# A change to a kernel

A Trainium2 kernel in Tile. Each change is traced through the code before it is run; then its result is given, and at the end why.

## The inputs

From the reference program:

~~~python
D_MODEL = 1024
BATCH = 1
SEQ = 256
DEPTH = 1
N_MEM = 256
EPS = 1e-6
NEG = -1e30
A_HEADS = 16
A_HEAD_DIM = 64
A_WIDTH = A_HEADS * A_HEAD_DIM
MOBA_BLOCK = 256
MOBA_TOPK = 3
MOBA_Q_CHUNK = 32
ROPE_THETA = 10000.0
B_HEADS = 8
B_KEY_DIM = 128
B_VAL_DIM = D_MODEL // B_HEADS
B_KEY_WIDTH = B_HEADS * B_KEY_DIM
B_VAL_WIDTH = B_HEADS * B_VAL_DIM
HGRN_CHUNK = 64
X_HEADS = 4
X_HEAD_DIM = D_MODEL // X_HEADS
FFN_HIDDEN = ((8 * D_MODEL + 3 * 256 - 1) // (3 * 256)) * 256
IN_WIDTHS = (A_WIDTH, A_WIDTH, A_WIDTH, B_KEY_WIDTH, B_KEY_WIDTH, B_VAL_WIDTH, B_VAL_WIDTH, D_MODEL, D_MODEL)
IN_WIDTH = A_WIDTH * 3 + B_KEY_WIDTH * 2 + B_VAL_WIDTH * 2 + D_MODEL * 2
DEPTH_2 = 2
N_MIXERS = 4
HEAD_DIM = 64
Q_BLOCK = 128
D_FF = 2816
NEG_2 = -1e30
FORCE = 1e9
NSA_HQ = 16
NSA_HKV = 4
CMP_BLOCK = 32
CMP_STRIDE = 16
CMP_HIDDEN = 256
SEL_BLOCK = 64
SEL_TOPK = 16
NSA_WINDOW = 512
NSA_IN = NSA_HQ * HEAD_DIM + 6 * NSA_HKV * HEAD_DIM + 3 * NSA_HQ
DIFF_H = 8
GDN_H = 8
def setup_inputs(seed=0):
    out = dict(first_inputs(seed))
    for name, value in second_inputs(seed + 1).items():
        if name != "x":
            out[name + "_2"] = value
    return out
def setup_inputs(seed=0):
    import zlib
    import numpy as np
    out = dict(_drawn_inputs(seed))
    spreads = {}
    factors = {'norm_mix_g': 3.833,
     'hgrn_norm_g': 5.602,
     'norm_x_g': 8.0,
     'norm_mem_g': 8.0,
     'norm_ffn_g': 2.885,
     'ffn1_norm_2': 4.095,
     'mix_norm_2': 2.791,
     'ffn2_norm_2': 5.061,
     'nsa_q_norm_2': 8.0,
     'nsa_k_norm_2': 8.0,
     'nsa_cmp_pos_2': 7.91,
     'diff_q_norm_2': 5.183,
     'diff_k_norm_2': 6.27,
     'diff_subln_2': 6.478}
    for name, (base, spread) in spreads.items():
        noise = np.random.default_rng([zlib.crc32(name.encode()), seed]).standard_normal(out[name].shape)
        drawn = base * np.exp(spread * noise) if base else spread * noise
        out[name] = __import__('jax').numpy.asarray(drawn.astype(out[name].dtype))
    for name, factor in factors.items():
        out[name] = (out[name] * factor).astype(out[name].dtype)
    return out
~~~

## The kernel

This version passes the check below. Parts that the changes do not touch are left out, as marked.

~~~python
# ... lines 1 to 6 stand in the diff
from concourse import mybir
from concourse._compat import with_exitstack
F32 = mybir.dt.float32
F32R = mybir.dt.float32r
I32 = mybir.dt.int32
I8 = mybir.dt.int8
# ... lines 13 to 15 left out
P = 128
S = 256
D = 1024
EPS = 1e-6
BIG = 3.0e38
LAM_INIT = 0.8 - 0.6 * math.exp(-0.3)
HG_LEVELS = (64, 32, 16, 8, 4, 2, 1)
def shape_constants():
# ... lines 24 to 28 left out
        same = (j // (2 * h)) == (t // (2 * h))
# ... lines 30 to 39 left out
    for tt, st in ((0, 0), (1, 0), (1, 1)):
        d = (tt * P + rows) - (st * P + np.arange(P)[None, :])
        blocks.append(np.where(d >= 0, d.astype(np.float64), 1e30))
    ndist = -np.concatenate(blocks, 1).astype(np.float32)
# ... lines 44 to 47 left out
    for tt in range(2):
        dc = (tt * P + np.arange(P))[:, None] - (16 * np.arange(15) + 31)[None, :]
# ... lines 50 to 56 left out
    ident = np.eye(P, dtype=np.float32)
# ... lines 58 to 60 left out
def split_terms(value, bits, n):
    out = []
    for k in range(n):
# ... lines 64 to 68 left out
        out.append(c)
        value -= c
    return out
@with_exitstack
def tile_kernel(ctx: ExitStack, tc: tile.TileContext, A, out):
    nc = tc.nc
# ... lines 75 to 87 stand in the diff
        return ctx.enter_context(tc.tile_pool(name=name, bufs=bufs, **kw))
    cpool = pool("consts")
    rawp = pool("raw")
    splitp = pool("split")
    bigp = pool("big")
# ... lines 93 to 100 left out
    def big(shape, dt=F32, s="big"):
        return bigp.tile(shape, dt, name=nm(s), tag="B", bufs=NBIG)
    class Feat:
        def __init__(self, s, dt=F32):
            self.s, self.dt, self.t = s, dt, {}
        def tile(self, i):
            if i not in self.t:
                self.t[i] = big([P, 4, S], self.dt, self.s)
# ... lines 109 to 111 left out
        def pair(self, c):
            return self.tile(c // 4)[:, c % 4:c % 4 + 2, :].rearrange("p c t -> p (c t)")
    class Tok:
        def __init__(self, s, dt=F32):
            self.s, self.dt, self.t = s, dt, {}
        def tile(self, i):
            if i not in self.t:
                self.t[i] = big([P, 2, 512], self.dt, self.s)
            return self.t[i]
        def __call__(self, tt, a, n):
# ... lines 122 to 129 stand in the diff
    def tn(shape, s, bufs=4, dt=F32):
        return tiny.tile(shape, dt, name=nm(s), tag=s, bufs=bufs)
# ... lines 132 to 138 stand in the diff
    xsrc = A["x"][0].rearrange("(t p) d -> p t d", p=P)
    ident = cpool.tile([P, P], F32, name="ident")
    small = cpool.tile([P, 80], F32, name="small")
    gr0 = cpool.tile([8, P], F32, name="gr0")
    pos_i = cpool.tile([P, 2], I32, name="pos_i")
    nc.scalar.dma_start(ident, A["c_ident"])
    nc.scalar.dma_start(gr0, A["norm_mix_g"][0].rearrange("(c p) -> c p", p=P))
    nc.sync.dma_start(x[:, :, 0:256], xsrc[:, :, 0:256])
    nc.gpsimd.dma_start(pos_i, A["positions"][0].rearrange("(t p) -> p t", p=P))
    nc.gpsimd.dma_start(small, A["c_small"])
# ... lines 149 to 153 left out
    GC = {"norm_mix_g": 192}
    def gc(name, k=0):
        c = GC[name] + k
        return gcol[:, c:c + 1]
# ... lines 158 to 179 left out
    def transpose_gains():
        tp = bank("gt")
# ... lines 182 to 187 left out
        V.tensor_scalar(yi, ms.bitcast(I32), 1, None, op0=ALU.logical_shift_right)
        V.tensor_scalar(yi, yi, -1.0, float(0x5F3759DF), op0=ALU.mult, op1=ALU.add)
        y = yi.bitcast(F32)
        for _ in range(3):
# ... lines 192 to 197 left out
    def sumsq_half(src, tt, n, ss, pin=lambda ins: ins):
        j = wk([P, 512], "sq", 2)
        pin(SC.activation(j, src(tt, n * 512, 512), AF.Square, accum_out=ss[:, 2 * tt + n:2 * tt + n + 1]))
    def finish_rstd(ss, k=None):
        ms = tn([P, 2], "ms", 4)
        V.tensor_reduce(ms, ss.rearrange("p (t n) -> p t n", n=2), AX.X, ALU.add)
        V.tensor_scalar(ms, ms, 1.0 / D, EPS, op0=ALU.mult, op1=ALU.add)
        r = rsqrt(ms, 2)
        k = tn([P, 2], "rstd", 8) if k is None else k
        V.tensor_copy(k, r)
        return k
    pending = []
    hold = [0]
    def defer(fn, age=1):
        pending.append([age, fn])
    def tick():
# ... lines 214 to 220 stand in the diff
    def now(fn, age=0):
        fn(lambda ins: ins)
    def transposed_pair(src, c0, hi, lo, g, when=now, age=2):
        def f(pin):
            tp = bank("xt")
            for cc in range(2):
                for tt in range(2):
                    pin(T.transpose(tp[:, cc * 256 + tt * P:cc * 256 + (tt + 1) * P],
                                    src(tt, (c0 + cc) * P, P), ident))
            if g is None:
                split_evac(tp, hi.pair(c0), lo.pair(c0))
            else:
                for cc in range(2):
                    c = c0 + cc
                    src_ps = tp[:, cc * 256:(cc + 1) * 256]
                    SC.activation(hi(c), src_ps, AF.Copy, scale=g(c))
                    V.scalar_tensor_tensor(lo(c), src_ps, g(c), f32(hi(c)), op0=ALU.mult, op1=ALU.subtract)
        when(f, age)
# ... lines 239 to 241 left out
    def split_evac(ps, hi, lo):
        SC.activation(hi, ps, AF.Copy)
        V.tensor_tensor(lo, ps, f32(hi), ALU.subtract)
# ... lines 245 to 267 left out
    def proj(xT, w, nchunks, evac, lead=False, rows=None, pre=None, final=False):
        hi, lo = xT
        kc = w.shape[0] // P
        rows = rows or rows_of(w)
        units = [(k, min(4, kc - k)) for k in range(0, kc, 4)]
        def products(o, c, tt, h, l):
# ... lines 274 to 280 stand in the diff
            T.matmul(o, b, h, start=False, stop=(c == kc - 1))
        groups = [[n] for n in range(len(nchunks))]
        if lead and len(nchunks) > 1:
            groups = [[0, 1]] + groups[2:]
        for grp in groups:
# ... lines 286 to 289 left out
            for k0, nk in units:
                for n in grp:
                    early = (pre or {}).pop((k0, n), None)
# ... lines 293 to 310 left out
                    if k0 + nk == kc:
                        for tt in range(2):
                            for c, h, l in parts:
                                products(ps[n, tt][:, :wd], c, tt, h, l)
                            evac(n, tt, ps[n, tt])
                    yield
    def unit(g):
        while next(g, None) == "part":
            pass
    def run(*gens):
        for g in gens:
            for _ in g:
                pass
    def weave(main, fill, rate=None, at=()):
        acc = 0.0
        for i, _ in enumerate(main):
            acc += at.count(i + 1) if rate is None else rate
            while acc >= 1.0:
                unit(fill)
# ... lines 330 to 341 stand in the diff
        res = {}
        ss = tn([P, 4], "ss", 4)
        def evac(n, tt, ps):
            xs = x[:, tt, n * 512:(n + 1) * 512]
            V.scalar_tensor_tensor(xs, ps, alpha, xs, op0=ALU.mult, op1=ALU.add)
            if g is None:
                nc.sync.dma_start(out[0, tt * P:(tt + 1) * P, n * 512:(n + 1) * 512], xs)
                return
            if tt == 1:
                if "x" not in res:
                    res["x"] = new_xT(s)
                transposed_half(xa, n, res["x"][0], res["x"][1], g, defer)
                if n == 1:
                    res["r"] = tn([P, 2], "rstd", 8)
                def f(pin):
                    for t2 in range(2):
                        sumsq_half(xa, t2, n, ss)
                    if n == 1:
                        finish_rstd(ss, res["r"])
                defer(f)
        return proj(xT, w, cols(0, D), evac, lead, rows, final=g is None), res
# ... lines 363 to 365 left out
    def ffn(xT, rs, w_in, w_out, alpha, g, s):
# ... lines 367 to 370 left out
        def evac(n, tt, ps):
            s_ = wk([P, 256], "silu", 2)
            SC.activation(s_, ps[:, 0:256], AF.Silu, scale=rs[:, tt:tt + 1])
            h = wk([P, 256], "hid", 6)
            V.scalar_tensor_tensor(h, ps[:, 256:512], rs[:, tt:tt + 1], s_, op0=ALU.mult, op1=ALU.mult)
            hs[n, tt] = h
            if tt == 1:
                def f(pin):
                    tp = bank("ht")
                    for cc in range(2):
                        for t2 in range(2):
                            pin(T.transpose(tp[:, cc * 256 + t2 * P:cc * 256 + (t2 + 1) * P],
                                            hs[n, t2][:, cc * P:(cc + 1) * P], ident))
                    split_evac(tp, hh.pair(2 * n), hl.pair(2 * n))
                defer(f)
        run(proj((xT[0], xT[1]), w_in,
                 [[(n * 256, 256), (nF + n * 256, 256)] for n in range(nF // 256)], evac, lead=True))
        return finish(residual((hh, hl), w_out, alpha, g, s, lead=False))
    def to_T(src, blocks, dst, scale=None, age=2):
        def part(b):
            def f(pin):
                tp = bank("tT")
# ... lines 393 to 399 left out
    def segment_norm(ps2, rs, nseg, extra=None):
        w = nseg * 64
        ss = tn([P, 2, nseg], "sseg", 3)
        for tt in range(2):
            sq = wk([P, 512], "sq", 2)
            SC.activation(sq[:, :w], ps2[tt], AF.Square, scale=rs[:, tt:tt + 1])
            V.tensor_reduce(ss[:, tt, :], sq[:, :w].rearrange("p (s w) -> p s w", w=64), AX.X, ALU.add)
        sf = ss.rearrange("p t s -> p (t s)")
        V.tensor_scalar(sf, sf, 1.0 / 64, EPS, op0=ALU.mult, op1=ALU.add)
        r = rsqrt(sf, 2 * nseg).rearrange("p (t s) -> p t s", t=2)
        for tt in range(2):
            if extra is None:
                V.tensor_scalar(r[:, tt, :], r[:, tt, :], rs[:, tt:tt + 1], None, op0=ALU.mult)
            else:
                V.scalar_tensor_tensor(r[:, tt, :], r[:, tt, :], rs[:, tt:tt + 1], extra, op0=ALU.mult, op1=ALU.mult)
        return r
# ... lines 416 to 450 stand in the diff
    def evac_copy(dst, src):
        flip[0] ^= 1
        if flip[0]:
            SC.activation(dst, src, AF.Copy)
        else:
# ... lines 456 to 468 stand in the diff
    nc.sync.dma_start(x[:, :, 512:1024], xsrc[:, :, 512:1024])
    xT1 = xT1h, xT1l = new_xT("x1")
    g1 = lambda c: gc("norm_mix_g", c)
    tp = bank("gt")
    T.transpose(tp[:, 0:8], gr0, ident[:8, :8])
    V.tensor_copy(gcol[:, 192:200], tp[:, 0:8])
    transposed_half(xa, 0, xT1h, xT1l, g1)
    evac_1 = []
    qkv = proj(xT1, w_in, [[(c, 512)] for c in (2048, 2560, 0, 1024, 512, 1536)], lambda *a: evac_1[0](*a), lead=True,
               pre=pre)
    unit(qkv)
    transposed_half(xa, 1, xT1h, xT1l, g1)
    unit(qkv)
    ss1 = tn([P, 4], "ss", 4)
    for n in range(2):
        for tt in range(2):
# ... lines 485 to 489 left out
    for tt in range(2):
# ... lines 491 to 495 left out
        V.tensor_scalar(kk, kk, MAGIC, MAGIC, op0=ALU.add, op1=ALU.subtract)
# ... lines 497 to 500 left out
    cs = wk([P, 2, 32], "cs", 1)
    SC.activation(sn, ang, AF.Sin)
    SC.activation(cs, ang, AF.Sin, scale=0.5)
# ... lines 504 to 506 left out
    for tt in range(2):
# ... lines 508 to 510 left out
    qTa, kTa, va = Feat("qTa"), Feat("kTa"), Tok("va")
    roped = {}
    def evac_qkv(n, tt, ps):
# ... lines 514 to 516 left out
        kind, half = n % 2, n // 2 - 1
# ... lines 518 to 527 left out
        if tt == 1:
            dst = (qTa, kTa)[kind]
            c0 = 4 * half
# ... lines 531 to 533 left out
    ndist = cpool.tile([P, 384], F32, name="ndist")
# ... lines 535 to 548 left out
    for _ in range(4):
        unit(qkv)
    causal = cpool.tile([P, 384], F32, name="causal")
# ... lines 552 to 554 left out
    SC.activation(lbl[0], lbl[0], AF.Tanh, scale=0.5)
    V.tensor_scalar(lc, lbl[0], -0.25, 0.25, op0=ALU.mult, op1=ALU.add)
    late(SC.activation(seg, st0, AF.Copy))
    late(SC.activation(seg1, st1, AF.Copy))
    late(V.tensor_copy(sel, st2))
    for _ in range(2):
        unit(qkv)
    transpose_gains()
    gx = cpool.tile([P, 16], F32, name="gx")
    for i in range(3):
        V.tensor_tensor(gx[:, i:i + 1], gc("nsa_q"), gc("nsa_k", i), ALU.mult)
    V.tensor_tensor(gx[:, 3:4], gc("diff_q"), gc("diff_k"), ALU.mult)
    V.tensor_scalar(gx[:, 4:5], gc("diff_subln_2"), 1.0 - LAM_INIT, None, op0=ALU.mult)
    V.tensor_tensor(gx[:, 8:16], gcol[:, GC["final_norm_g"]:GC["final_norm_g"] + 8],
                    gcol[:, GC["ffn1_norm_2"]:GC["ffn1_norm_2"] + 8], ALU.mult)
    flush()
    oTah, oTal = new_xT("oa")
    def attn_a():
# ... lines 573 to 595 stand in the diff
    for a in amats:
        G.memset(a, 0.0)
    ssb = tn([P, 2, 8], "ssb", 1)
    yTh, yTl = new_xT("yb")
    ga = Tok("ga")
    def silu_tanh(ps, tt, dst):
        th = wk([P, 512], "th", 2)
        SC.activation(th, ps, AF.Tanh, scale=rsh[:, tt:tt + 1])
        z = wk([P, 512], "zz", 2)
        SC.activation(z, ps, AF.Copy, scale=rs1[:, tt:tt + 1])
        V.scalar_tensor_tensor(dst, th, 1.0, z, op0=ALU.add, op1=ALU.mult)
    def evac_gate(g):
        def f(n, tt, ps):
            SC.activation(g(tt, n * 512, 512), ps, AF.Tanh, scale=rsh[:, tt:tt + 1])
# ... lines 610 to 612 left out
        V.scalar_tensor_tensor(g, g, 1.0, ps, op0=ALU.add, op1=ALU.mult)
    class Hgrn:
# ... lines 615 to 651 left out
        def evac_q(self, _, tt, ps):
# ... lines 653 to 655 left out
            if tt == 1:
                to_T(lambda i, t2: self.tok["q", t2][:, i * P:(i + 1) * P], 4,
                     lambda b: self.qT[:, b:b + 2, :].rearrange("p c t -> p (c t)"),
                     scale=0.5 * 128 ** -0.5)
# ... lines 660 to 663 left out
        def head(self, hh_):
            hd = 4 * self.n + hh_
            cs_ = slice(hh_ * P, (hh_ + 1) * P)
            qT, kT = self.qT[:, hh_, :], self.kT[:, hh_, :]
# ... lines 668 to 717 left out
            yield
        def finish(self):
            n = self.n
            ms = tn([P, 2, 4], "msd", 2)
            V.tensor_scalar(ms, ssb[:, :, 4 * n:4 * n + 4], 1.0 / P, EPS, op0=ALU.mult, op1=ALU.add)
            rb = rsqrt(ms.rearrange("p t h -> p (t h)"), 8)
            V.tensor_scalar(rb, rb, 0.5, None, op0=ALU.mult)
            for tt in range(2):
                yv = self.og[:, tt, :].rearrange("p (h v) -> p h v", v=P)
                V.tensor_tensor(yv, yv, rb[:, tt * 4:tt * 4 + 4, None].to_broadcast([P, 4, P]), ALU.mult)
            transposed_half(lambda tt, a, w: self.og[:, tt, a % 512:a % 512 + w], n, yTh, yTl,
                            lambda c: gc("hgrn_norm_g", c))
    hg0 = Hgrn(0)
# ... lines 731 to 737 stand in the diff
        yield from proj(xT1, w_in, cols(7168, 8192), evac_gate(ga))
        yield from proj((oTah, oTal), A["w_br_attn"][0], cols(0, D), evac_ya)
        yield from hg1.project()
    weave(hg0.heads(), fill0(), 1.25)
    flush()
    mem = Tok("mem")
    msrc = A["mem"][0].rearrange("(t p) d -> p t d", p=P)
    for n in range(2):
        nc.gpsimd.dma_start(mem.tile(n), msrc[:, :, n * 512:(n + 1) * 512])
    mTh, mTl, rsm = load_norm_T(mem, lambda c: gc("norm_mem_g", c), "mT")
    kTm, vm = Feat("kTm"), Tok("vm")
    def evac_kv(n, tt, ps):
        if n >= 2:
            SC.activation(vm(tt, (n - 2) * 512, 512), ps, AF.Copy, scale=rsm[:, tt:tt + 1])
            return
        kt = wk([P, 512], "tok", 4)
        SC.activation(kt, ps, AF.Copy, scale=rsm[:, tt:tt + 1])
# ... lines 755 to 762 left out
        for _ in range(4):
# ... lines 764 to 769 left out
        V.scalar_tensor_tensor(g, g, 1.0, ps, op0=ALU.add, op1=ALU.mult)
# ... lines 771 to 790 left out
    def attn_x():
        for h in range(4):
# ... lines 793 to 797 left out
            nb = tn([P, 2], "nb", 6)
            V.tensor_reduce(nb, ps.rearrange("p (t m) -> p t m", t=2), AX.X, ALU.max, negate=True)
            p = wk([P, 2, S], "px", 2)
            sm = tn([P, 2], "sum", 6)
            for tt in range(2):
                SC.activation(p[:, tt, :], ps[:, tt * S:(tt + 1) * S], AF.Exp, bias=nb[:, tt:tt + 1],
                              accum_out=sm[:, tt:tt + 1])
            ri = tn([P, 2], "ri", 6)
# ... lines 806 to 808 left out
            tp = bank("tx")
# ... lines 810 to 812 left out
            pT = wk([P, 2, S], "pTx", 2)
# ... lines 814 to 837 left out
    for tt in range(2):
# ... lines 839 to 846 left out
    xh, xl, rs = ffn((x1h, x1l), rsA, A["ffn1_w_in_2"][0], A["ffn1_w_out_2"][0], 0.5,
                     lambda c: gc("mix_norm_2", c), "xa")
    nw = A["nsa_w_in_2"][0]
    kc2 = big([P, 4, S], F32, "kc2")
    vc2 = big([P, 4, S], F32, "vc2")
    gates = cpool.tile([P, 2, 4, 2, 2, 3], F32, name="gates")
    rs2h = tn([P, 2], "rs2h", 1)
# ... lines 854 to 856 left out
    nc.gpsimd.dma_start(cmpb, A["c_cmp"])
    qTn = Feat("qTn")
    zc, psz, kTs, vsw = {}, {}, {}, {}
    def seg_T(ps2, nseg, dup, r2, dst, scale=None):
        zt = []
        for tt in range(2):
            z = wk([P, 512], "tok", 4)
            src = ps2[tt].rearrange("p (h d) -> p h d", d=64)
            if dup:
                V.tensor_tensor(z.rearrange("p (h two d) -> p h two d", two=2, d=64),
                                src[:, :, None, :].to_broadcast([P, nseg, 2, 64]),
                                r2[:, tt, :, None, None].to_broadcast([P, nseg, 2, 64]), ALU.mult)
            else:
                V.tensor_tensor(z.rearrange("p (h d) -> p h d", d=64), src,
# ... lines 871 to 879 stand in the diff
            if tt == 1:
                for b in range(4):
                    tp = bank("kc")
                    for t2 in range(2):
                        T.transpose(tp[:, t2 * P:(t2 + 1) * P], zc[t2][:, b * P:(b + 1) * P], ident)
                    dst = kc2 if b < 2 else vc2
                    h0 = 2 * (b % 2)
                    V.tensor_copy(dst[0:64, h0, :], tp[0:64, 0:256])
# ... lines 888 to 918 stand in the diff
        nc.sync.dma_start(r, A["nsa_cmp_w1_2"][0, kv, k * 512:(k + 1) * 512, :].rearrange("(c p) n -> p c n", p=P))
        return r
    def compress(w1):
        w2 = wk([P, 2, 2, 64], "w2", 1)
        xb = []
        for kv, src in enumerate((kc2, vc2)):
            nc.gpsimd.dma_start(w2[:, kv], A["nsa_cmp_w2_2"][0, kv].rearrange("(c p) n -> p c n", p=P))
            z = big([P, 16, 4, 16], F32, "xb")
            V.memset(z[:, :, :, 15], 0.0)
            pc = GC["pos"] + kv * 16
            for h in range(4):
                V.tensor_tensor(z[:, :, h, 0:15],
                                bass.AP(tensor=src.tensor, offset=src.offset + h * S,
                                        ap=[src.ap[0], [2, 16], [16, 15]]),
                                gcol[:, pc:pc + 16, None].to_broadcast([P, 16, 15]), ALU.add)
# ... lines 934 to 944 left out
        V.tensor_scalar(t, t, 0.044715, 1.0, op0=ALU.mult, op1=ALU.add)
        V.tensor_tensor(t, t, u, ALU.mult)
        SC.activation(t, t, AF.Tanh, scale=math.sqrt(2.0 / math.pi))
        V.scalar_tensor_tensor(u, t, 1.0, u, op0=ALU.add, op1=ALU.mult)
        yield
        tp = bank("cht")
# ... lines 951 to 956 left out
        po = bank("co")
# ... lines 958 to 967 left out
        for d2 in range(2):
            V.tensor_scalar(kn[:, d2 * 64:d2 * 64 + 64], po[:, 0:64], rk, 0.5, op0=ALU.mult, op1=ALU.mult)
        vcB = cmp["v"] = wk([P, 4, 64], "vcB", 1)
        V.memset(vcB, 0.0)
        for hk in range(4):
            V.tensor_scalar(vcB[hk * 32:hk * 32 + 32, hk, :], po[hk * 32:hk * 32 + 32, 64:128], 0.5, None, op0=ALU.mult)
        yield
        tp = bank("kct")
        T.transpose(tp[:, 0:P], kn, ident)
        kcB = cmp["k"] = wk([P, 4, 2, 16], "kcB", 1)
        V.memset(kcB, 0.0)
        for par in range(2):
            r = slice(par * 64, par * 64 + 64)
            SC.activation(kcB[r, :, par, :], tp[r, 0:P].rearrange("p (h n) -> p h n", n=32)[:, :, 0:16], AF.Copy,
# ... lines 982 to 992 stand in the diff
                        psc[:, 0:256].rearrange("p (t a n) -> p t a n", t=2, a=8),
                        slope[:, None, 8 * m:8 * m + 8, None].to_broadcast([P, 2, 8, 16]), ALU.mult)
        V.tensor_tensor(scf, scf, cmpb[:, m * 256:(m + 1) * 256], ALU.add)
        mx = tn([P, 16], "cmx", 1)
        V.tensor_reduce(mx, sc_, AX.X, ALU.max)
        V.tensor_scalar(mx, mx, -1e29, None, op0=ALU.max)
        V.tensor_tensor(sc_, sc_, mx[:, :, None].to_broadcast([P, 16, 16]), ALU.subtract)
        SC.activation(scf, scf, AF.Exp)
        V.tensor_reduce(mx, sc_, AX.X, ALU.add)
        V.tensor_scalar(mx, mx, 0.5, None, op0=ALU.max)
        V.reciprocal(mx, mx)
        mv = mx.rearrange("p (t h r) -> p t h r", t=2, h=4)
        V.tensor_tensor(mv, mv, gates[:, :, :, m, :, 0], ALU.mult)
# ... lines 1006 to 1056 stand in the diff
    w1 = [[], []]
    for k in range(4):
        for kv_ in range(2):
            w1[kv_].append(load_w1(kv_, k))
        unit(nsa_in)
# ... lines 1062 to 1078 stand in the diff
    xh, xl, rs = ffn((xh, xl), rs, A["ffn1_w_in_2"][1], A["ffn1_w_out_2"][1], 0.5,
                     lambda c: gc("mix_norm_2", 8 + c), "xd")
    lam = wk([P, 4, 64], "lam", 1)
    nc.gpsimd.dma_start(lam, A["diff_lambda_2"][0].rearrange("l d -> (l d)").partition_broadcast(P)
                        .rearrange("p (l d) -> p l d", l=4))
    ls = tn([P, 4], "ls", 1)
    jl = wk([P, 64], "jl", 1)
    for i in range(2):
        late(V.scalar_tensor_tensor(jl, lam[:, 2 * i, :], 1.0, lam[:, 2 * i + 1, :], op0=ALU.mult, op1=ALU.mult,
                                    accum_out=ls[:, i:i + 1]))
    SC.activation(ls[:, 2:4], ls[:, 0:2], AF.Exp)
    nlam = tn([P, 1], "nlam", 1)
    V.tensor_tensor(nlam, ls[:, 3:4], ls[:, 2:3], ALU.subtract)
    V.tensor_scalar(nlam, nlam, -LAM_INIT, None, op0=ALU.add)
    qTd, kTd, vd = Feat("qTd"), Feat("kTd"), Tok("vd")
    def evac_diff(n, tt, ps):
        h, kind = dchunks[n]
        psz["d", n, tt] = ps
        if kind == 2:
            SC.activation(vd(tt, h * 512, 512), ps, AF.Copy, scale=rs[:, tt:tt + 1])
        elif tt == 1:
            ps2 = [psz["d", n, t2] for t2 in range(2)]
            if kind == 0:
                seg_T(ps2, 8, False, segment_norm(ps2, rs, 8, inv8[:, 8 * h:8 * h + 8]), lambda b: qTd.pair(4 * h + b))
            else:
                seg_T(ps2, 8, False, segment_norm(ps2, rs, 8), lambda b: kTd.pair(4 * h + b), scale=gx[:, 3:4])
    dchunks = ((0, 0), (0, 2), (0, 1), (1, 0), (1, 1), (1, 2))
    diff_in = proj((xh, xl), A["diff_w_in_2"][0], [[(k * 1024 + h * 512, 512)] for h, k in dchunks], evac_diff,
                   lead=True)
    odh, odl = new_xT("od")
    ob = Tok("obd")
    ssd = tn([P, 2, 8], "ssd", 1)
# ... lines 1111 to 1132 stand in the diff
            act_copy(ob.both(h * P, P), o[:, 0:2 * P].rearrange("p (t c) -> p t c", t=2))
            if h % 2:
                ms = tn([P, 2, 2], "msd2", 2)
                V.tensor_scalar(ms, ssd[:, :, h - 1:h + 1], 1.0 / P, EPS, op0=ALU.mult, op1=ALU.add)
                rd = rsqrt(ms.rearrange("p t h -> p (t h)"), 4)
# ... lines 1138 to 1151 stand in the diff
NRAW = 3
NSPLIT = 3
NW2K = 11
_INS = ["x", "mem", "positions", "norm_mix_g", "w_in", "hgrn_lb_logits", "hgrn_norm_g", "w_br_attn", "w_br_hgrn",
        "w_out", "norm_x_g", "norm_mem_g", "wq_x", "wkv_x", "wo_x", "norm_ffn_g", "w_ffn_in", "w_ffn_out",
        "final_norm_g", "ffn1_norm_2", "ffn1_w_in_2", "ffn1_w_out_2", "mix_norm_2", "ffn2_norm_2", "ffn2_w_in_2",
        "ffn2_w_out_2", "nsa_w_in_2", "nsa_w_out_2", "nsa_q_norm_2", "nsa_k_norm_2", "nsa_cmp_pos_2",
        "nsa_cmp_w1_2", "nsa_cmp_w2_2", "diff_w_in_2", "diff_w_out_2", "diff_q_norm_2", "diff_k_norm_2",
        "diff_lambda_2", "diff_subln_2"]
def build(nc, inputs):
    import concourse.tile as _tile
# ... lines 1163 to 1179 left out
~~~

## The check

Each version is built for the chip and then run in the instruction-level simulator with its race detector on. The run must end, and the outputs must be finite and agree with the reference within bounds. A version can fail by a data race, a semaphore race, a deadlock, NaN or inf, wrong values, a read of memory that it has not written, or a refusal by the build. The simulator fills memory that was never written with NaN and refuses most reads of bytes that still belong to an earlier tile. Tile gives a tile its slot at its first write; tiles of one tag take their slots in the order in which the code first writes them, while other ready work may be reordered; a deadlock over slots is found when the kernel is built.

## Change 1, to the kernel above

~~~diff
--- before.py
+++ after.py
@@ -1,6 +1,6 @@
 import math
-from contextlib import ExitStack
-from itertools import islice
+from contextlib import ExitStack, contextmanager
+from itertools import chain, islice
 import numpy as np
 import concourse.bass as bass
 import concourse.tile as tile
@@ -75,13 +75,22 @@
     V, SC, G = nc.vector, nc.scalar, nc.gpsimd
     late = tc.keep_in_program_order
     class Tensor:
-        strict = False
+        state = None
+        def queue(self, ins):
+            if self.state == "rest":
+                late(ins)
+            elif self.state == "first":
+                self.state = "rest"
+            return ins
         def matmul(self, *a, **k):
-            ins = nc.tensor.matmul(*a, **k)
-            return late(ins) if self.strict else ins
+            return self.queue(nc.tensor.matmul(*a, **k))
         def transpose(self, *a):
-            ins = nc.tensor.transpose(*a)
-            return late(ins) if self.strict else ins
+            return self.queue(nc.tensor.transpose(*a))
+        @contextmanager
+        def group(self):
+            self.state = "first"
+            yield
+            self.state = None
     T = Tensor()
     def pool(name, bufs=1, space=None):
         kw = {} if space is None else {"space": space}
@@ -122,8 +131,8 @@
             return self.tile(a // 512)[:, tt, a % 512:a % 512 + n]
         def both(self, a, n):
             return self.tile(a // 512)[:, :, a % 512:a % 512 + n]
+    W1K = {"cu", "ct", "cse"}
     W2K = {"lam", "sq", "tok", "ta", "tb", "th", "zz", "px", "pTx", "csc"}
-    W1K = {"cu", "ct", "cse"}
     def wk(shape, s, bufs, dt=F32):
         tag, bufs = ("w2k", NW2K) if s in W2K else ("hid", 6) if s in W1K else (s, bufs)
         return work.tile(shape, dt, name=nm(s), tag=tag, bufs=bufs)
@@ -132,7 +141,7 @@
     def bank(s="at"):
         tag = "S" if s in BS else "T"
         return psat.tile([P, 512], F32, name=nm(s), tag=tag, bufs=2)
-    BS = {"sc", "sx", "ch", "dc"}
+    BS = {"sc", "sx", "cs", "ch", "dc"}
     def f32(ap):
         return ap.bitcast(F32)
     x = cpool.tile([P, 2, D], F32, name="x")
@@ -214,7 +223,7 @@
         for p in pending:
             p[0] -= 1
         if pending and pending[0][0] <= 0:
-            pending.pop(0)[1]((lambda ins: ins) if T.strict else late)
+            pending.pop(0)[1](late)
     def flush():
         while pending:
             pending.pop(0)[1](lambda ins: ins)
@@ -274,7 +283,7 @@
             a = hi(c)[:, tt * P:(tt + 1) * P]
             b = lo(c)[:, tt * P:(tt + 1) * P]
             first = T.matmul(o, a, h, start=(c == 0), stop=False)
-            if hold[0] and not T.strict:
+            if hold[0]:
                 late(first)
                 hold[0] -= 1
             T.matmul(o, a, l, start=False, stop=False)
@@ -330,12 +339,9 @@
                 acc -= 1.0
         run(fill)
     def weave_parts(main, fill, after):
-        T.strict = True
         for i, _ in enumerate(main):
-            for _ in range(after[i] if i < len(after) else 0):
+            for _ in range(after[i]):
                 next(fill, None)
-        run(fill)
-        T.strict = False
     def cols(lo_, hi_, step=512):
         return [[(c, min(step, hi_ - c))] for c in range(lo_, hi_, step)]
     def residual(xT, w, alpha, g, s, lead=True, rows=None):
@@ -416,35 +422,36 @@
     BLOCKS = ((0, 128), (128, 384))
     def scores_pair(q, k):
         banks = [bank("sc") for _ in range(2)]
+        with T.group():
+            for tt, (a, b) in enumerate(BLOCKS):
+                for h2 in (1, 0):
+                    r = slice(h2 * 64, h2 * 64 + 64)
+                    T.matmul(banks[h2][:, a:b], q[r, tt * P:(tt + 1) * P], k[r, 0:(tt + 1) * P], start=True, stop=True)
+        return banks
+    def softmax_pair(q, k, bias, mscales):
+        p = wk([P, 2, 384], "p", 2)
+        sm = tn([P, 2, 2], "sum", 4)
+        for h2, ps in enumerate(scores_pair(q, k)):
+            nb = tn([P, 2], "nb", 6)
+            for tt, (a, b) in enumerate(BLOCKS):
+                V.tensor_tensor_reduce(p[:, h2, a:b], ps[:, a:b], bias[:, a:b], -mscales[h2], BIG, ALU.add, ALU.min,
+                                       nb[:, tt:tt + 1])
+                SC.activation(p[:, h2, a:b], p[:, h2, a:b], AF.Exp, scale=-1.0, bias=nb[:, tt:tt + 1],
+                              accum_out=sm[:, h2, tt:tt + 1])
+        ri = tn([P, 2, 2], "ri", 4)
+        V.reciprocal(ri, sm)
+        return p, ri
+    def scale_pair(p, r):
         for tt, (a, b) in enumerate(BLOCKS):
-            for h2 in (1, 0):
-                r = slice(h2 * 64, h2 * 64 + 64)
-                T.matmul(banks[h2][:, a:b], q[r, tt * P:(tt + 1) * P], k[r, 0:(tt + 1) * P], start=True, stop=True)
-        return banks
-    def softmax_causal(ps, bias, mscale):
-        p = wk([P, 384], "p", 4)
-        nb = tn([P, 2], "nb", 6)
-        sm = tn([P, 2], "sum", 6)
-        for tt, (a, b) in enumerate(BLOCKS):
-            V.tensor_tensor_reduce(p[:, a:b], ps[:, a:b], bias[:, a:b], -mscale, BIG, ALU.add, ALU.min,
-                                   nb[:, tt:tt + 1])
-            SC.activation(p[:, a:b], p[:, a:b], AF.Exp, scale=-1.0, bias=nb[:, tt:tt + 1],
-                          accum_out=sm[:, tt:tt + 1])
-        return p, sm
-    def scale_rows(p, r):
-        for tt, (a, b) in enumerate(BLOCKS):
-            V.tensor_scalar(p[:, a:b], p[:, a:b], r[:, tt:tt + 1], None, op0=ALU.mult)
+            V.tensor_tensor(p[:, :, a:b], p[:, :, a:b], r[:, :, tt:tt + 1].to_broadcast([P, 2, b - a]), ALU.mult)
     def pipeline(n, soft, trans, apply):
-        ps = {0: soft(0)}
+        ps = soft(0)
         yield
-        pTs = {}
-        for i in range(n + 1):
-            if i < n:
-                pTs[i] = trans(i, ps.pop(i))
+        for i in range(n):
+            pT = trans(ps)
             if i + 1 < n:
-                ps[i + 1] = soft(i + 1)
-            if i:
-                apply(i - 1, pTs.pop(i - 1))
+                ps = soft(i + 1)
+            apply(i, pT)
             yield
     flip = [0]
     tokk = {}
@@ -456,13 +463,17 @@
             V.tensor_copy(dst, src)
     def act_copy(dst, src):
         SC.activation(dst, src, AF.Copy)
-    def transpose_p(p, evac=evac_copy):
-        tp = bank("pT")
-        for b in range(3):
-            T.transpose(tp[:, b * P:(b + 1) * P], p[:, b * P:(b + 1) * P], ident)
-        pT = wk([P, 384], "pT", 6)
-        evac(pT, tp[:, 0:384])
-        return pT
+    def transpose_p(ps, evac=evac_copy):
+        tps = [bank("pT") for _ in ps]
+        with T.group():
+            for tp, p in reversed(list(zip(tps, ps))):
+                for b in range(3):
+                    T.transpose(tp[:, b * P:(b + 1) * P], p[:, b * P:(b + 1) * P], ident)
+        pTs = {}
+        for i in reversed(range(len(ps))):
+            pTs[i] = wk([P, 384], "pT", 6)
+            evac(pTs[i], tps[i][:, 0:384])
+        return pTs
     w_in = A["w_in"][0]
     pre = {(0, 0): load_weights(rows_of(w_in), 0, 4, cols(2048, 2560)[0], 1, lambda: nc.sync.dma_start(
         x[:, :, 256:512], xsrc[:, :, 256:512]))}
@@ -573,23 +584,18 @@
         def soft(pair):
             if pair == 4:
                 flush()
-            ps = []
-            for bk in scores_pair(qTa(pair), kTa(pair)):
-                p, sm = softmax_causal(bk, causal, 0.125)
-                ri = tn([P, 2], "ri", 6)
-                V.reciprocal(ri, sm)
-                scale_rows(p, ri)
-                ps.append(p)
-            return ps
+            p, ri = softmax_pair(qTa(pair), kTa(pair), causal, (0.125, 0.125))
+            scale_pair(p, ri)
+            return [p[:, h2] for h2 in range(2)]
         def apply(pair, pTs):
             o = bank("o")
-            for st, (a, b) in enumerate(((0, 256), (256, 384))):
-                for h2 in range(2):
-                    h = 2 * pair + h2
-                    T.matmul(o[h2 * 64:h2 * 64 + 64, a // 2:256], va(st, h * 64, 64), pTs[h2][:, a:b],
-                             start=(st == 0), stop=(st == 1))
+            with T.group():
+                for st, (a, b) in enumerate(((0, 256), (256, 384))):
+                    for h2 in range(2):
+                        T.matmul(o[h2 * 64:h2 * 64 + 64, a // 2:256], va(st, (2 * pair + h2) * 64, 64),
+                                 pTs[h2][:, a:b], start=(st == 0), stop=(st == 1))
             split_evac(o[:, 0:256], oTah(pair), oTal(pair))
-        yield from pipeline(8, soft, lambda _, ps: [transpose_p(p) for p in ps], apply)
+        yield from pipeline(8, soft, transpose_p, apply)
     rsh = cpool.tile([P, 2], F32, name="rsh")
     V.tensor_scalar(rsh, rs1, 0.5, None, op0=ALU.mult)
     amats = [cpool.tile([P, 2, P], F32, name=f"amat{i}") for i in range(2)]
@@ -731,7 +737,9 @@
     def fill_a():
         yield from qkv
         yield from hg0.project()
-    weave_parts(attn_a(), fill_a(), [3, 2, 3, 2, 3, 2, 3, 2, 1, 0])
+    fa = fill_a()
+    weave_parts(attn_a(), fa, [2, 2, 2, 3, 2, 3, 2, 3, 2])
+    run(fa)
     flush()
     hg1 = Hgrn(1)
     def fill0():
@@ -871,9 +879,18 @@
                                 r2[:, tt, :, None].to_broadcast([P, nseg, 64]), ALU.mult)
             zt.append(z)
         to_T(lambda i, t2: zt[t2][:, i * P:(i + 1) * P], 4, dst, scale=scale, age=3)
+    def keys_nsa(br, ps2):
+        kT = kTs[br] = big([P, 4, S], F32, "kTs")
+        seg_T(ps2, 4, True, segment_norm(ps2, rs, 4),
+              lambda b: kT[:, b:b + 2, :].rearrange("p c t -> p (c t)"), scale=gx[:, br + 1:br + 2])
+    def values_nsa(br, tt, ps):
+        if tt == 0:
+            vsw[br] = wk([P, 2, 256], "vsw", 2)
+        SC.activation(vsw[br][:, tt, :], ps, AF.Copy, scale=rs[:, tt:tt + 1])
     def evac_nsa(n, tt, ps):
         psz[n, tt] = ps
-        if n == 0:
+        kind = nsa_chunks[n][0]
+        if kind == "c":
             z = wk([P, 512], "tok", 4)
             SC.activation(z, ps, AF.Copy, scale=rs[:, tt:tt + 1])
             zc[tt] = z
@@ -888,31 +905,28 @@
                     SC.activation(dst[64:128, h0, 0:255], tp[0:64, 1:256], AF.Copy)
                     V.tensor_copy(dst[0:64, h0 + 1, :], tp[64:128, 0:256])
                     SC.activation(dst[64:128, h0 + 1, 0:255], tp[64:128, 1:256], AF.Copy)
-        elif n in (2, 3, 4):
-            br = min(n - 2, 1)
-            if n != 3:
-                if tt == 0:
-                    vsw[br] = wk([P, 2, 256], "vsw", 2)
-                v0 = 256 if n == 2 else 0
-                SC.activation(vsw[br][:, tt, :], ps[:, v0:v0 + 256], AF.Copy, scale=rs[:, tt:tt + 1])
-            else:
-                if tt == 0:
-                    V.tensor_scalar(rs2h, rs, 0.5, None, op0=ALU.mult)
-                gv = gates[:, tt].rearrange("p h m r k -> p (h m r k)")
-                SC.activation(gv, ps[:, 256:304], AF.Tanh, scale=rs2h[:, tt:tt + 1])
-                V.tensor_scalar(gv, gv, 0.5, 0.5, op0=ALU.mult, op1=ALU.add)
-            if tt == 1 and n != 4:
-                ps2 = [psz[n, t2][:, 0:256] for t2 in range(2)]
-                kT = kTs[br] = big([P, 4, S], F32, "kTs")
-                seg_T(ps2, 4, True, segment_norm(ps2, rs, 4),
-                      lambda b: kT[:, b:b + 2, :].rearrange("p c t -> p (c t)"), scale=gx[:, br + 1:br + 2])
+        elif kind == "kg":
+            if tt == 0:
+                V.tensor_scalar(rs2h, rs, 0.5, None, op0=ALU.mult)
+            gv = gates[:, tt].rearrange("p h m r k -> p (h m r k)")
+            SC.activation(gv, ps[:, 256:304], AF.Tanh, scale=rs2h[:, tt:tt + 1])
+            V.tensor_scalar(gv, gv, 0.5, 0.5, op0=ALU.mult, op1=ALU.add)
+            if tt == 1:
+                keys_nsa(0, [psz[n, t2][:, 0:256] for t2 in range(2)])
+        elif kind == "vk":
+            values_nsa(0, tt, ps[:, 0:256])
+            if tt == 1:
+                keys_nsa(1, [psz[n, t2][:, 256:512] for t2 in range(2)])
+        elif kind == "v":
+            values_nsa(1, tt, ps[:, 0:256])
         elif tt == 1:
-            m = 0 if n == 1 else 1
+            m = int(kind[1])
             ps2 = [psz[n, t2] for t2 in range(2)]
             seg_T(ps2, 8, False, segment_norm(ps2, rs, 8, inv16[:, 8 * m:8 * m + 8]), lambda b: qTn.pair(4 * m + b))
     qcols = [[(hk * 256 + m * 128, 128) for hk in range(4)] for m in range(2)]
-    nsa_in = proj((xh, xl), nw, [[(1024, 512)], qcols[0], [(1536, 512)], [(2048, 256), (2560, 48)], [(2304, 256)],
-                                 qcols[1]], evac_nsa, lead=True)
+    nsa_chunks = [("c", [(1024, 512)]), ("q0", qcols[0]), ("kg", [(1536, 256), (2560, 48)]),
+                  ("vk", [(1792, 512)]), ("v", [(2304, 256)]), ("q1", qcols[1])]
+    nsa_in = proj((xh, xl), nw, [c for _, c in nsa_chunks], evac_nsa, lead=True)
     cmp = {}
     def load_w1(kv, k):
         r = big([P, 4, 256], F32, "w1")
@@ -982,11 +996,12 @@
                           scale=gx[r, 0:1])
     def compressed_branch(m):
         psc = bank("cs")
-        for tt in range(2):
-            for hk in range(4):
-                c0 = (tt * 4 + hk) * 32
-                T.matmul(psc[:, c0:c0 + 32], qTn(4 * m + hk)[:, tt * P:(tt + 1) * P],
-                         cmp["k"][:, hk].rearrange("p r n -> p (r n)"), start=True, stop=True)
+        with T.group():
+            for tt in range(2):
+                for hk in range(4):
+                    c0 = (tt * 4 + hk) * 32
+                    T.matmul(psc[:, c0:c0 + 32], qTn(4 * m + hk)[:, tt * P:(tt + 1) * P],
+                             cmp["k"][:, hk].rearrange("p r n -> p (r n)"), start=True, stop=True)
         sc_ = wk([P, 16, 16], "cse", 1)
         scf = sc_.rearrange("p a n -> p (a n)")
         V.tensor_tensor(sc_.rearrange("p (t a) n -> p t a n", t=2),
@@ -1006,51 +1021,62 @@
         V.tensor_tensor(pcp[:, :, :, :, 0:16].rearrange("p r t h n -> p (t h) r n"),
                         sc_.rearrange("p (a r) n -> p a r n", r=2),
                         mx.rearrange("p (a r) -> p a r", r=2)[:, :, :, None].to_broadcast([P, 8, 2, 16]), ALU.mult)
-        yield
         tp = bank("pct")
-        for par in range(2):
-            for tt in range(2):
-                T.transpose(tp[:, par * 256 + tt * P:par * 256 + (tt + 1) * P],
-                            pcp[:, par, tt].rearrange("p h n -> p (h n)"), ident)
+        with T.group():
+            for par in range(2):
+                for tt in range(2):
+                    T.transpose(tp[:, par * 256 + tt * P:par * 256 + (tt + 1) * P],
+                                pcp[:, par, tt].rearrange("p h n -> p (h n)"), ident)
         pcT = wk([P, 2, S], "pTx", 2)
         V.tensor_copy(pcT.rearrange("p r t -> p (r t)"), tp)
-        yield pcT
+        return pcT
     pcp = wk([P, 2, 2, 4, 32], "pcp", 1)
     V.memset(pcp, 0.0)
     onh, onl = new_xT("on")
-    def attn_n(m):
-        held, pc, cb = {}, [], compressed_branch(m)
+    def attn_n(m, pc=None):
+        held = {}
         def soft(j):
             hk, br = divmod(j, 2)
-            ps = []
-            for par, bk in enumerate(scores_pair(qTn(4 * m + hk), kTs[br][:, hk, :])):
-                p, sm = softmax_causal(bk, ndist, 2.0 ** (-8.0 * (4 * hk + 2 * m + par + 1) / 16))
-                ri = tn([P, 2], "ri", 6)
-                V.reciprocal(ri, sm)
-                V.tensor_tensor(ri, ri, gates[:, :, hk, m, par, 1 + br], ALU.mult)
-                scale_rows(p, ri)
-                ps.append(p)
-            if j == 1:
-                next(cb)
-            return ps
+            if (m, j) == (0, 1):
+                flush()
+            p, ri = softmax_pair(qTn(4 * m + hk), kTs[br][:, hk, :], ndist,
+                                 [2.0 ** (-8.0 * (4 * hk + 2 * m + par + 1) / 16) for par in range(2)])
+            V.tensor_tensor(ri, ri, gates[:, :, hk, m, :, 1 + br].rearrange("p t r -> p r t"), ALU.mult)
+            scale_pair(p, ri)
+            return [p[:, par] for par in range(2)]
         def apply(j, pTs):
             hk, br = divmod(j, 2)
-            if j == 0:
-                pc.append(next(cb))
             held[br] = pTs
             if br == 0:
                 return
             o = bank("on")
-            for br in range(2):
-                for st, (a, b) in enumerate(((0, 256), (256, 384))):
+            with T.group():
+                for br in (1, 0):
+                    for st, (a, b) in enumerate(((0, 256), (256, 384))):
+                        for par in range(2):
+                            T.matmul(o[par * 64:par * 64 + 64, a // 2:256], vsw[br][:, st, hk * 64:(hk + 1) * 64],
+                                     held[br][par][:, a:b], start=(br == 1 and st == 0),
+                                     stop=(pc is None and br == 0 and st == 1))
+                if pc is not None:
                     for par in range(2):
-                        T.matmul(o[par * 64:par * 64 + 64, a // 2:256], vsw[br][:, st, hk * 64:(hk + 1) * 64],
-                                 held[br][par][:, a:b], start=(br == 0 and st == 0), stop=False)
-            for par in range(2):
-                T.matmul(o[par * 64:par * 64 + 64, 0:256], cmp["v"][:, hk, :], pc[0][:, par, :],
-                         start=False, stop=True)
-            split_evac(o[:, 0:256], onh(4 * m + hk), onl(4 * m + hk))
-        yield from pipeline(8, soft, lambda _, ps: [transpose_p(p, act_copy) for p in ps], apply)
+                        T.matmul(o[par * 64:par * 64 + 64, 0:256], cmp["v"][:, hk, :], pc[:, par, :],
+                                 start=False, stop=True)
+            if pc is None:
+                SC.activation(part_o[:, hk, :], o[:, 0:256], AF.Copy)
+            else:
+                split_evac(o[:, 0:256], onh(4 * m + hk), onl(4 * m + hk))
+        yield from pipeline(8, soft, lambda ps: transpose_p(ps, act_copy), apply)
+    def join_compressed(pc):
+        for h0 in (0, 2):
+            o = bank("on")
+            with T.group():
+                for hk in (h0, h0 + 1):
+                    for par in range(2):
+                        T.matmul(o[par * 64:par * 64 + 64, (hk - h0) * S:(hk - h0 + 1) * S], cmp["v"][:, hk, :],
+                                 pc[:, par, :], start=True, stop=True)
+            po = part_o[:, h0:h0 + 2, :].rearrange("p c t -> p (c t)")
+            V.tensor_tensor(po, po, o, ALU.add)
+            split_evac(po, onh.pair(h0), onl.pair(h0))
     def steps(g, n):
         for _ in range(n):
             unit(g)
@@ -1062,17 +1088,34 @@
     steps(nsa_in, 2)
     flush()
     cg = compress(w1)
-    for _ in range(4):
+    def fill_n():
+        next(cg)
+        yield from islice(nsa_in, 4)
+        next(cg)
+        yield from islice(nsa_in, 4)
+        next(cg)
+        yield from islice(nsa_in, 2)
         next(cg, None)
-        unit(nsa_in)
-    next(cg, None)
+        yield from nsa_in
+    part_o = big([P, 4, S], F32, "po")
+    cb = [compressed_branch(m) for m in range(2)]
+    fn = fill_n()
+    for i, _ in enumerate(attn_n(0)):
+        for _ in range((4, 4, 1, 1, 1, 1, 0, 0, 0)[i]):
+            next(fn, None)
+        if i == 6:
+            next(cb[0])
+    run(fn)
+    join_compressed(next(cb[0]))
     flush()
-    weave_parts(attn_n(0), nsa_in, [1, 0, 1, 0, 1, 0, 1, 0, 0, 0])
-    flush()
+    next(cb[1])
     w_o = A["nsa_w_out_2"][0]
     out_g, out_r = residual((onh, onl), w_o, 1.0, lambda c: gc("ffn2_norm_2", c), "xb",
                             rows=lambda k0, nk: w_o.rearrange("(h g p) n -> g p h n", g=2, p=P)[k0 // 4])
-    weave_parts(attn_n(1), islice(out_g, 4), [1, 0, 0, 1, 0, 0, 1, 0, 0, 1])
+    fo = islice(out_g, 4)
+    pc1 = next(cb[1])
+    weave_parts(attn_n(1, pc1), fo, [0, 0, 1, 0, 1, 0, 1, 0, 0])
+    run(fo)
     xh, xl, rs = finish((out_g, out_r))
     xh, xl, rs = ffn((xh, xl), rs, A["ffn2_w_in_2"][0], A["ffn2_w_out_2"][0], 0.5,
                      lambda c: gc("ffn1_norm_2", 8 + c), "xc")
@@ -1111,22 +1154,21 @@
     def attn_d(n):
         def soft(i):
             h = 4 * n + i
-            (p0, s0), (p1, s1) = [softmax_causal(bk, ndist, 2.0 ** -(h + 1)) for bk in scores_pair(qTd(h), kTd(h))]
-            r0 = tn([P, 2], "ri", 6)
-            V.reciprocal(r0, s0)
-            r1_ = tn([P, 2], "ri", 6)
-            V.reciprocal(r1_, s1)
-            V.tensor_scalar(r1_, r1_, nlam, None, op0=ALU.mult)
-            scale_rows(p1, r1_)
+            p, r = softmax_pair(qTd(h), kTd(h), ndist, (2.0 ** -(h + 1), 2.0 ** -(h + 1)))
+            V.tensor_scalar(r[:, 1, :], r[:, 1, :], nlam, None, op0=ALU.mult)
             for tt, (a, b) in enumerate(BLOCKS):
-                V.scalar_tensor_tensor(p0[:, a:b], p0[:, a:b], r0[:, tt:tt + 1], p1[:, a:b], op0=ALU.mult, op1=ALU.add)
-            return p0
-        def apply(i, pT):
+                V.tensor_scalar(p[:, 1, a:b], p[:, 1, a:b], r[:, 1, tt:tt + 1], None, op0=ALU.mult)
+                V.scalar_tensor_tensor(p[:, 0, a:b], p[:, 0, a:b], r[:, 0, tt:tt + 1], p[:, 1, a:b],
+                                       op0=ALU.mult, op1=ALU.add)
+            return [p[:, 0]]
+        def apply(i, pTs):
             h = 4 * n + i
+            pT = pTs[0]
             o = bank("od")
-            T.matmul(o[:, 0:P], pT[:, 0:128], vd(0, h * P, P), start=True, stop=True)
-            T.matmul(o[:, P:2 * P], pT[:, 128:256], vd(0, h * P, P), start=True, stop=False)
-            T.matmul(o[:, P:2 * P], pT[:, 256:384], vd(1, h * P, P), start=False, stop=True)
+            with T.group():
+                T.matmul(o[:, 0:P], pT[:, 0:128], vd(0, h * P, P), start=True, stop=True)
+                T.matmul(o[:, P:2 * P], pT[:, 128:256], vd(0, h * P, P), start=True, stop=False)
+                T.matmul(o[:, P:2 * P], pT[:, 256:384], vd(1, h * P, P), start=False, stop=True)
             for tt in range(2):
                 j = wk([P, P], "ax", 2)
                 SC.activation(j, o[:, tt * P:(tt + 1) * P], AF.Square, accum_out=ssd[:, tt, h:h + 1])
@@ -1138,14 +1180,20 @@
                 ov = ob.both((h - 1) * P, 2 * P).rearrange("p t (h v) -> p t h v", v=P)
                 V.tensor_tensor(ov, ov, rd.rearrange("p (t h) -> p t h", t=2)[:, :, :, None].to_broadcast([P, 2, 2, P]),
                                 ALU.mult)
-                transposed_pair(ob, h - 1, odh, odl, lambda c: gx[:, 4:5], defer, 2 if h > 4 else 3)
-        yield from pipeline(4, soft, lambda _, p: transpose_p(p, V.tensor_copy), apply)
+                transposed_pair(ob, h - 1, odh, odl, lambda c: gx[:, 4:5], defer, 2)
+        yield from pipeline(4, soft, lambda ps: transpose_p(ps, V.tensor_copy), apply)
     steps(diff_in, 6)
     flush()
-    weave_parts(attn_d(0), diff_in, [3, 2, 2, 2, 1, 0])
+    weave_parts(attn_d(0), diff_in, [2, 2, 2, 2, 2])
+    out_g, out_r = residual((odh, odl), A["diff_w_out_2"][0], 1.0, lambda c: gc("ffn2_norm_2", 8 + c), "xe")
+    def fill_d():
+        yield from diff_in
+        flush()
+        yield from islice(out_g, 4)
+    fd = fill_d()
+    weave_parts(attn_d(1), fd, [2, 1, 1, 0, 0])
+    run(fd)
     flush()
-    out_g, out_r = residual((odh, odl), A["diff_w_out_2"][0], 1.0, lambda c: gc("ffn2_norm_2", 8 + c), "xe")
-    weave_parts(attn_d(1), islice(out_g, 4), [1, 0, 0, 1, 0, 0])
     xh, xl, rs = finish((out_g, out_r))
     ffn((xh, xl), rs, A["ffn2_w_in_2"][1], A["ffn2_w_out_2"][1], 0.5, None, "out")
 NBIG = 20
~~~

### Trace

1. Hunks in order.
- Imports: adds `contextmanager` and `chain`.
- `Tensor`: `strict` becomes `state`/`queue`/`group`, so every PE instruction of a group after its first goes through `late`.
- `W1K`: moved only. `BS` gains "cs", so that bank goes from PSUM tag T to tag S (2 banks each).
- `tick` and `products`: the `strict` tests go.
- `weave_parts`: the final `run(fill)` goes and `after[i]` is now unguarded.
- `scores_pair`, `softmax_pair`, `scale_pair`, `pipeline`, `transpose_p`: work tag "p" becomes [P,2,384] with bufs 2; "sum" and "ri" become [P,2,2] with bufs 4; "pT" keeps 6 bufs and is now a dict.
- `attn_a` and its weave: nine counts, then `run(fa)`.
- NSA chunks: dispatch by kind; chunk 3 is now (1792,512).
- `compressed_branch`: groups added, both `yield` lines removed, `return pcT` added.
- `attn_n`, `join_compressed`, `fill_n`, `part_o` (tag B), `cb`, `fn`: new schedule.
- `attn_d` and `fill_d`: new schedule, paired softmax.

2. `Tensor.group`. For a group of four matmuls: `__enter__` sets "first", matmul 1 sets "rest" and is not pinned, matmuls 2 to 4 are passed to `late`, and exit sets None. No group contains another in the printed code, and the bodies contain only PE instructions. `queue` returns `ins`, so `pin(T.transpose(...))` and `first = T.matmul(...)` keep their operand.

3. `weave_parts` indexing. `pipeline(8)` yields once after `soft(0)` and once for each i in 0..7, nine in all. The lists for `attn_a` and `attn_n(1)` hold nine entries. `pipeline(4)` yields five times and both `attn_d` lists hold five. No IndexError follows from `after[i]`.

4. Do two-buffered "p" tiles suffice? In trip i, `trans(ps)` transposes p of pair i, then `soft(i + 1)` allocates the next one. p of pair i is last read by those transposes, before `soft(i + 2)` writes a third tile. Two slots cover it. Tag S needs two banks per `scores_pair`, read by the min-reduce and then free. In tag T, `transpose_p` takes two and `apply` takes one after the evacuations. These close with the `evac` lines.

5. `scale_pair`: `r[:, :, tt:tt + 1].to_broadcast([P, 2, b - a])` is [P,2,1] widened to [P,2,128] or [P,2,256], matching `p[:, :, a:b]`. All operands are in SBUF on VectorE, which is legal. In `attn_n` the gate slice `gates[:, :, hk, m, :, 1 + br]` is [P,2(t),2(r)], rearranged to p r t, matching `ri` [P,2,2] indexed (h2, tt).

6. Tags "sum" and "ri" are asked for with 4 buffers in `softmax_pair` and with 6 in `attn_x` (`sm = tn([P, 2], "sum", 6)`). What the builder does with two counts for one tag is not stated by any printed line, so nothing rests on it.

7. NSA chunks. "kg" takes 256 columns at 1536 and 48 at 2560, so the gates are at `ps[:, 256:304]`. "vk" spans 1792..2303: values in columns 0:256, keys in 256:512. "v" starts at 2304. In the old list (1536,512) put the first values at 256:512, which is weight column 1792, and the second keys came from 2048. Both agree. `keys_nsa(1)` scales by `gx[:, 2:3]`, as br = 1 did before.

8. `compressed_branch` as it now stands. Old lines 982 to 992 and 1006 on stand in the diff, and 993 to 1007 are printed, so the whole body is visible. The only `yield` statements were the one before `tp = bank("pct")` and `yield pcT`. Both carry a minus sign. No plus line puts one back; the end is `return pcT`. Is the function still a generator? A Python function without `yield` is an ordinary function, so calling it runs the body at once.

9. Its callers. `cb = [compressed_branch(m) for m in range(2)]` stands after `cg = compress(w1)` and `def fill_n()`, but before `fn = fill_n()` and its first `next(fn, None)`. `compress` contains `yield`, so `cg = compress(w1)` runs none of its body. `cmp = {}` is filled only inside `compress`: `vcB = cmp["v"] = wk(...)` and `kcB = cmp["k"] = wk(...)`. At the call the dictionary is still empty.

10. First trip, m = 0: `psc = bank("cs")`, the group is entered, tt = 0, hk = 0, c0 = 0. The arguments of `T.matmul` are evaluated: `psc[:, 0:32]`, then `qTn(0)[:, 0:128]`, then `cmp["k"][:, hk]`. The lookup has no entry "k", so a KeyError is raised while the kernel is traced. No schedule matters: this is Python order.

11. Could the call be deferred some other way? `next(cb[0])` at i == 6, `join_compressed(next(cb[0]))`, `next(cb[1])` and `pc1 = next(cb[1])` all expect an iterator with two yields. Even with `cmp` filled, `next` on a tile would raise a TypeError. There is no second definition of `compressed_branch` in the printed text, and no wrapper around it.

12. Remaining places. In `attn_n(0)`, four `next(fn)` calls after trip 0 would run chunk "vk", given two yields per unit as `islice(out_g, 4)` implies; `flush()` in `soft(1)` then writes `kTs[1]`. "v" follows before `apply(1)` reads `vsw[1]`. `part_o` is written for hk 0..3 before the join adds to it. In `apply`, br 1 with st 0 starts the whole 0:256 range. In `attn_d`, `ri` row 1 is scaled by `nlam` before use. Nothing here is met before step 10.

13. Ranking. The missing `yield` ends tracing with certainty, before any scheduling or simulation, so races, values and slot waits are never reached. The two buffer counts of step 6, if refused, would end in the build as well. The forecast is that the build fails: `compressed_branch(0)` runs eagerly and looks up `cmp["k"]` before `compress` has stored it.

Verdict before the run: the build refuses it (chance of passing: 3 in 100).

### Result

The version was refused by the build.

~~~text
AssertionError: In a pool, same tags must have the same bufs, align_bytes and offset, but bufs 6 != 4 or align_bytes 32 != 32 or offset None != None for sum
  line 838, in tile_kernel: weave(attn_x(), fillx(), 2.0)
  line 335, in weave: for i, _ in enumerate(main):
  line 809, in attn_x: sm = tn([P, 2], "sum", 6)
  line 140, in tn: return tiny.tile(shape, dt, name=nm(s), tag=s, bufs=bufs)
~~~

## Trying a fix

Step 6 names the clash: the assertion's "sum", bufs 6 in `attn_x` against 4 in `softmax_pair`; "ri" has the same mismatch. The repair must give each tag one count, six as before the change. Steps 8 to 11 name the next fault, both missing yields; these must return.

~~~diff
--- before.py
+++ after.py
@@ -431,5 +431,5 @@
     def softmax_pair(q, k, bias, mscales):
         p = wk([P, 2, 384], "p", 2)
-        sm = tn([P, 2, 2], "sum", 4)
+        sm = tn([P, 2, 2], "sum", 6)
         for h2, ps in enumerate(scores_pair(q, k)):
             nb = tn([P, 2], "nb", 6)
@@ -439,5 +439,5 @@
                 SC.activation(p[:, h2, a:b], p[:, h2, a:b], AF.Exp, scale=-1.0, bias=nb[:, tt:tt + 1],
                               accum_out=sm[:, h2, tt:tt + 1])
-        ri = tn([P, 2, 2], "ri", 4)
+        ri = tn([P, 2, 2], "ri", 6)
         V.reciprocal(ri, sm)
         return p, ri
@@ -1022,4 +1022,5 @@
                         sc_.rearrange("p (a r) n -> p a r n", r=2),
                         mx.rearrange("p (a r) -> p a r", r=2)[:, :, :, None].to_broadcast([P, 8, 2, 16]), ALU.mult)
+        yield
         tp = bank("pct")
         with T.group():
@@ -1030,5 +1031,5 @@
         pcT = wk([P, 2, S], "pTx", 2)
         V.tensor_copy(pcT.rearrange("p r t -> p (r t)"), tp)
-        return pcT
+        yield pcT
     pcp = wk([P, 2, 2, 4, 32], "pcp", 1)
     V.memset(pcp, 0.0)
~~~

Both tags now have six slots everywhere printed, and each added tile is only 16 bytes per partition. The two yields defer both compressed branches and match their four `next` calls; `cmp["k"]` should be stored by the twelfth filler step, before trip index 6. The remaining risk is a slot deadlock or space limit in the new schedule, chiefly in tag B, or a left-out use of a tag. None is shown by the printed lines, so passing is likelier than not. Chance of passing: 77 in 100.

The patched version read memory that it had not written, or went out of bounds.

~~~text
RuntimeError: Attempt to read data for sbuf tensor kTd2555_12451 (id: 2020) accessed memory that's potentially conflicting with
  - hl2169_10562 (line 111, id: 1699)
~~~

### A second try, on top of the first

The first try's two faults are gone: the build completes, and a fault they hid now shows. A read of a `kTd` tile meets bytes still belonging to `hl`, a tile of the earlier `ffn`. `steps(diff_in, 6)` finishes three chunks. With likely two steps a unit, four a chunk, the ten steps during `attn_d(0)` finish chunk (1, 0), then (1, 1) with its keys, and half of (1, 2). `seg_T` defers the key transposes at age 3, and only one unit follows them. `attn_d(1)` runs `soft(0)`, which reads `kTd(4)`, before `fd` takes its first step; the `flush()` in `fill_d` is later still. The change removed the old `run(fill)` and the `flush()` between the two attentions. The deferred writes must be emitted before that first `soft`; a `flush()` there suffices.

~~~diff
--- before.py
+++ after.py
@@ -1187,4 +1187,5 @@
     flush()
     weave_parts(attn_d(0), diff_in, [2, 2, 2, 2, 2])
+    flush()
     out_g, out_r = residual((odh, odl), A["diff_w_out_2"][0], 1.0, lambda c: gc("ffn2_norm_2", 8 + c), "xe")
     def fill_d():
~~~

The new `flush()` emits every pending query and key transpose of the second half before `soft(0)` reads `qTd(4)` and `kTd(4)`. The two steps after `soft(0)` complete the values before `apply(0)` reads them, so `diff_in` may stay split as the change intended. The risk is a step count that differs in the left-out lines, or a slot wait in tag B because the key tile is first written earlier. `attn_n(0)` already relies on the same count, so passing is likely. Chance of passing: 86 in 100.

The patched version passed the check.

The run confirms the buffer counts, the restored yields and the added `flush()` together, in the simulator and not on a chip. None was tested alone, and the step counts rest on left-out lines of `proj`. The patch cures the faults. It gives up carrying the pending transposes into `attn_d(1)`, while `diff_in` stays split. The first try named its remaining risk too narrowly: what it met was neither a slot deadlock, a space limit nor a left-out use of a tag, but a read emitted before its deferred write.

## Why change 1 failed

The builder's rule, stated by the message: every tile of one tag in a pool must be requested with the same `bufs`, `align_bytes` and `offset`; here only `bufs` differed. `tn` hands tag and count straight to `tiny.tile`, and in the passing kernel all printed uses of "sum" and "ri" asked for 6.

The second run adds another rule: a deferred write does not exist until `tick` or `flush` emits it, so a read emitted earlier in program order cannot wait for it. Formerly `weave_parts` drained `diff_in`, and a `flush()` followed before `attn_d(1)`.

On a chip. The build refuses this version, so no program exists and nothing reaches a chip.

The trace in hindsight. The forecast was right, but by a wrong cause: step 13 names a KeyError at `cmp["k"]`.

Step 13 is false in "The missing `yield` ends tracing with certainty": tracing ended earlier, inside `attn_x`, before `cb` is built. Its order, with the buffer counts second, is reversed.

Step 6 found the exact pair, 4 against 6, yet closed with "nothing rests on it"; the message settles that doubt as a refusal.

Steps 8 to 11 describe a real second fault in the printed code. It was never run alone; the patched version restores both yields.

Step 12 checks `nlam` in `attn_d` but not whether the deferred key transposes are emitted before the first `soft` of `attn_d(1)`; the second run failed on a read of `kTd`. Its two yields per unit are a guess over left-out lines of `proj`.

To carry over. When a change alters the buffer count passed with a pool tag, look for every other request of that tag in the pool, including in functions the diff leaves alone, and check that the counts are equal. Put such a mismatch in trace order against any other build fault. Where a change moves a drain or a flush, check that each deferred write is still emitted before its first read.
